# A change to a kernel

A Trainium2 kernel in Tile. Each change is traced through the code before it is run; then its result is given, and at the end why.

## The inputs

From the reference program:

~~~python
D_MODEL = 1024
BATCH = 1
SEQ = 512
DEPTH = 2
N_MIXERS = 4
EPS = 1e-6
Q_BLOCK = 128
D_FF = 4 * D_MODEL
DSA_HEADS = 8
DSA_HEAD_DIM = D_MODEL // DSA_HEADS
IDX_HEADS = 8
IDX_DIM = 64
TOPK_MAX = 256
DSA_IN = 3 * D_MODEL + IDX_HEADS * IDX_DIM + IDX_DIM + IDX_HEADS
CONV_WIDTH = 31
MLA_HEADS = 16
MLA_Q_LORA = 384
MLA_KV_LORA = 256
MLA_NOPE = 64
MLA_ROPE = 32
MLA_V = 64
ROPE_THETA = 10000.0
MLA_IN = MLA_Q_LORA + MLA_KV_LORA + MLA_ROPE
GDN_HEADS = 8
GDN_DK = 128
GDN_DV = 128
GDN_CONV = 4
GDN_CHUNK = 64
GDN_HK = GDN_HEADS * GDN_DK
GDN_HV = GDN_HEADS * GDN_DV
GDN_IN = 2 * GDN_HK + 2 * GDN_HV + 2 * GDN_HEADS
_first_inputs = first_inputs
_narrow_inputs = first_inputs
N_EVEN = (DEPTH + 1) // 2
N_ODD = DEPTH // 2
NORM_EPS = 1e-6
RG_WIDTH = D_MODEL
RG_HEADS = 8
RG_HEAD_DIM = RG_WIDTH // RG_HEADS
RG_CONV = 4
RG_C = 8.0
RG_CONV_LEFT = 2
SC_WIDTH = D_MODEL
SC_CONV = 3
SC_CONV_LEFT = 1
EVEN_IN = 2 * RG_WIDTH + 4 * SC_WIDTH
EVEN_MIX = RG_WIDTH + SC_WIDTH
def setup_inputs(seed=0):
    out = dict(first_inputs(seed))
    for name, value in second_inputs(seed + 1).items():
        if name != "x":
            out[name + "_2"] = value
    return out
def setup_inputs(seed=0):
    import zlib
    import numpy as np
    out = dict(_drawn_inputs(seed))
    spreads = {}
    factors = {'even_norm_post_2': 2.693,
     'rg_conv_b_2': 8.0,
     'rg_gate_b_2': 8.0,
     'odd_norm_post_2': 3.616,
     'gla_norm_g_2': 3.165}
    for name, (base, spread) in spreads.items():
        noise = np.random.default_rng([zlib.crc32(name.encode()), seed]).standard_normal(out[name].shape)
        drawn = base * np.exp(spread * noise) if base else spread * noise
        out[name] = __import__('jax').numpy.asarray(drawn.astype(out[name].dtype))
    for name, factor in factors.items():
        out[name] = (out[name] * factor).astype(out[name].dtype)
    return out
~~~

## The kernel

This version passes the check below. Parts that the changes do not touch are left out, as marked.

~~~python
from contextlib import ExitStack
import concourse.bass as bass
import concourse.tile as tile
from concourse import mybir
from concourse._compat import with_exitstack
F32 = mybir.dt.float32
F32R = mybir.dt.float32r
U32 = mybir.dt.uint32
AF = mybir.ActivationFunctionType
ALU = mybir.AluOpType
PSUM = bass.MemoryType.PSUM
P = 128
NT = 512
KD = 8
EPS = 1e-6
NEG = -1e30
GONE = -3e38
TOPK = 128
TAPS = 31
NF = 64
WIN = 126
STEP = WIN - 30
NDFT = 3 * P + 2 * STEP
RAW = 7
SEQ = [tuple(_s) for _s in ("x0 x1 x2 z0 z1 x3 z2 z3 z4 x4 z5 z6 z7 x5 g0 x6 g1 x7 " + " ".join(f"g{_m}" for _m in range(2, 8))).split()]
SEQ = [(_a, int(_b)) for _a, _b in SEQ]
VEC = {}
# ... lines 28 to 36 left out
NVEC = _n
NEED = 16
@with_exitstack
def tile_model(ctx, tc, xT, wall, gwall, vecs, opost, wglr, bglr, wdw, dft, out):
    nc = tc.nc
    act, dve, pool, pe = nc.scalar, nc.vector, nc.gpsimd, nc.tensor
    NCH = wall.shape[0]
    ctx.enter_context(tc.manual_schedule())
    const = ctx.enter_context(tc.tile_pool(name="const", bufs=1))
    stage = ctx.enter_context(tc.tile_pool(name="stage", bufs=1))
    ring = ctx.enter_context(tc.tile_pool(name="ring", bufs=1))
    big = ctx.enter_context(tc.tile_pool(name="big", bufs=1))
    ps = ctx.enter_context(tc.tile_pool(name="ps", bufs=1, space=PSUM))
    R = 3
    AHEAD = 4
    RGH, XAB, DCH, HDH, TKH, FIN = 0.5, 4, 2, 1.3, 1.5, 0.8
    PQ = 2
    XCUTS, WCUTS = [(0, 1), (1, 2), (2, 4), (4, 6), (6, 8)], {1: 256, 2: 512, 4: 768, 6: 1024}
    HEAT, NHEAT = 128, 10
    YF = (1, 2)
    YU, YA, YB = (1, 1), (2, 3), (4, 3)
    CUTS = [(dve, 3, 8), (act, 0, 2), (dve, 2, 3)]
    DIRECT, TG = 1, 0.6
    HS = 1
    AT, AV, ATH, ATW = 3, 5, 2, 3
    def psum(tag, name):
        n = {"mm": 3, "a": 2, "b": 2, "c": 1}[tag]
        return ps.tile([P, NT], F32, tag=tag, name=name, bufs=n)
    st = {"split": 0, "dma": 0, "lo": [dve], "own": None, "credit": 0.0, "rot": 0}
    staged, ready = {}, {}
    def dma_to(p):
        while st["dma"] <= min(p, NCH - 1):
            j = st["dma"]
            t = stage.tile([P, 1024], F32, tag="stg", name="stg", bufs=AHEAD)
            nc.sync.dma_start(t, wall[j])
            staged[j] = t
            st["dma"] += 1
    def slot(pool_, n):
        return [pool_.tile([P, 1024], F32R, tag=t, name=t, bufs=n) for t in ("whi", "wlo")]
    def split_to(i):
        while st["split"] <= min(i, NCH - 1):
            c = st["split"]
            dma_to(c + AHEAD - 1)
            src = staged.pop(c)
            own = st["own"](c) if st["own"] else None
            hi, lo = own or slot(ring, R)
            eng = st["lo"][c % len(st["lo"])]
            act.activation(hi, src, AF.Copy)
            eng.tensor_tensor(out=lo, in0=src, in1=hi, op=ALU.subtract)
            ready[c] = (hi, lo)
            st["split"] += 1
    cur = [0]
    def weights(ahead=None):
        i = cur[0]
        cur[0] += 1
        split_to(i + (R - 1 if ahead is None else ahead))
        return ready.pop(i)
    bg = []
    WAIT = 1
# ... lines 96 to 119 left out
    def drain():
        while bg:
            step()
    def mac(o, hi, lo, k, w, xh, xl, first, last, ns=slice(0, NT)):
        pe.matmul(o, lhsT=hi[:, w], rhs=xh[:, k, ns], start=first, stop=False)
        pe.matmul(o, lhsT=hi[:, w], rhs=xl[:, k, ns], start=False, stop=False)
        pe.matmul(o, lhsT=lo[:, w], rhs=xh[:, k, ns], start=False, stop=last)
    def chunk(o, xh, xl, hook=0, wt=None, ks=range(KD), ns=slice(0, NT), mid=None):
        hi, lo = wt or weights()
        for k in ks:
            mac(o, hi, lo, k, slice(k * P, (k + 1) * P), xh, xl, k == 0, k == KD - 1, ns)
            if mid and k == 3:
                mid()
            if k % 2 and hook:
                step(hook)
    HALVES = [slice(0, 64), slice(64, P)]
    HT = [slice(0, NT // 2), slice(NT // 2, NT)]
    def kouter2(xh, xl, lag, feed, after, tick=lambda: None, finish=None):
        outs = [None, None]
        tags = [("mm", "mm", "mm", "c"), ("a", "a", "b", "b")]
        wp = {}
        def part(half, k, n):
            hi, lo = wp[k]
            w = slice((n % 2) * 256, (n % 2) * 256 + 256)
            mac(outs[half][n // 2][:, w], hi, lo, k, slice(n * P, (n + 1) * P), xh, xl, k == 0 and n % 2 == 0, k == KD - 1 and n % 2 == 1, HT[half])
# ... lines 145 to 165 left out
    vec = const.tile([P, NVEC], F32, name="vec")
    nc.sync.dma_start(vec[:, :NEED], vecs[:, :NEED])
    def V(name, i=0, n=1):
        o = VEC[name] + i
        return vec[:, o:o + n]
    warm = const.tile([P, 1], F32, name="warm")
    dve.memset(warm, 0.0)
    act.activation(warm, warm, AF.Copy)
    h = big.tile([P, KD, NT], F32, name="h")
    XH = big.tile([P, KD, NT], F32R, name="XH")
    XL = big.tile([P, KD, NT], F32R, name="XL")
    w01 = [stage.tile([P, 1024], F32, tag="stg", name="stg", bufs=AHEAD) for c in range(2)]
    at = 0
# ... lines 179 to 185 left out
    rs = const.tile([P, NT], F32, name="rs")
# ... lines 187 to 189 left out
    for _ in range(NHEAT):
        pe.matmul(hot[:, :HEAT], lhsT=heat[:, :P], rhs=heat, start=True, stop=True)
    ident = const.tile([P, P], F32, name="ident")
    dve.memset(ident, 1.0)
    pool.affine_select(ident, ident, pattern=[[-1, P]], compare_op=ALU.is_equal, fill=0.0, base=0, channel_multiplier=1)
    onesc = const.tile([P, 1], F32, name="onesc")
    dve.memset(onesc, 1.0 / 1024)
    eps = const.tile([P, 1], F32, name="eps")
# ... lines 198 to 200 left out
    rs2 = const.tile([P, NT], F32, name="rs2")
    sacc = const.tile([P, NT], F32, name="sacc")
    sacc2 = const.tile([P, NT], F32, name="sacc2")
    tmp_pool = [None]
    def tmp(name="t"):
        return tmp_pool[0].tile([P, NT], F32, tag="t", name=name, bufs=tmp_pool[1])
    def operand(k, g, ts=slice(0, NT), eng=dve):
        act.activation(XH[:, k, ts], h[:, k, ts], AF.Copy, scale=g)
        if eng is pool:
            t = tmp("hg")
            pool.tensor_scalar(t[:, ts], h[:, k, ts], g, None, op0=ALU.mult)
            pool.tensor_tensor(out=XL[:, k, ts], in0=t[:, ts], in1=XH[:, k, ts], op=ALU.subtract)
        else:
            dve.scalar_tensor_tensor(XL[:, k, ts], h[:, k, ts], g, XH[:, k, ts].bitcast(F32), op0=ALU.mult, op1=ALU.subtract)
    def add_sq(k, src, acc, scale=1.0, eng=pool):
        if k == 0:
            act.activation(acc, src, AF.Square, scale=scale)
        else:
            t = tmp("sq")[:, :src.shape[-1]]
            act.activation(t, src, AF.Square, scale=scale)
            eng.tensor_tensor(out=acc, in0=acc, in1=t, op=ALU.add)
    def prime(func):
        act.activation(warm, warm, func)
    def means(m, acc, col, scale_col, js=range(4)):
        for j in js:
            pe.matmul(m[:, col + j:col + j + 1], lhsT=acc[:, j * P:(j + 1) * P], rhs=scale_col, start=True, stop=True)
    def spread(dst, cols, js=range(4), tag="c"):
        b = psum(tag, "spread")
        for j in js:
            pe.transpose(b[:, j * P:(j + 1) * P], cols[:, j:j + 1].to_broadcast([P, P]), ident)
        s = slice(js[0] * P, (js[-1] + 1) * P)
        act.activation(dst[:, s], b[:, s], AF.Copy)
    def small(name):
        return const.tile([P, 4], F32, tag="small", name=name, bufs=6)
    def rsqrt_cols(dst, src):
        s = small("sd")
        n = src.shape[-1]
        act.activation(s[:, :n], src, AF.Sqrt, bias=eps)
        dve.reciprocal(dst, s[:, :n])
    rc = const.tile([P, 4], F32, name="rc")
    def stats(acc):
        m = psum("c", "mean")
        means(m, acc, 0, onesc)
        rsqrt_cols(rc, m[:, 0:4])
    def new_h(k, g):
        operand(k, g)
        add_sq(k, h[:, k, :], sacc)
    def split(dh, dl, src):
        act.activation(dh, src, AF.Copy)
        dve.tensor_tensor(out=dl, in0=src, in1=dh, op=ALU.subtract)
    with ExitStack() as d1:
        dp = d1.enter_context(tc.tile_pool(name="dsa", bufs=1))
        tmp_pool[:] = [dp, 5]
        kT = dp.tile([P, 8, NT], F32, name="kT")
        vS = dp.tile([P, 4, 1024], F32, name="vS")
        mb = [dp.tile([P, (j + 1) * P], F32, name=f"mb{j}") for j in range(4)]
        rT = dp.tile([P, 4], F32, name="rT")
        wiT = dp.tile([P, 4, 8], F32, name="wiT")
        ones64 = dp.tile([64, 64], F32, name="ones64")
# ... lines 260 to 263 left out
        at = 0
# ... lines 265 to 274 left out
        pre = d2.enter_context(tc.tile_pool(name="pre", bufs=1))
        qi = pre.tile([P, 8, NT], F32R, name="qi")
        qf = pre.tile([P, 4, NT], F32, name="qf")
        score = [None] + [pre.tile([P, (j + 1) * P], F32, name=f"score{j}") for j in range(1, 4)]
        work = [None] + [pre.tile([P, (j + 1) * P], F32, name=f"work{j}") for j in range(1, 4)]
        kiH = pre.tile([P, NT], F32R, name="kiH")
        kiL = pre.tile([P, NT], F32R, name="kiL")
        m8 = pre.tile([P, 8], F32, name="m8")
        kw = pre.tile([P, NT], F32, name="kw")
# ... lines 284 to 301 left out
        def qsplit(m):
            for i, (a, b) in enumerate((HALVES, HALVES[::-1])):
                act.activation(qi[a, 2 * m + i, :], qf[a, m, :], AF.Copy)
                dve.tensor_tensor(out=qi[b, 2 * m + i, :], in0=qf[a, m, :], in1=qi[a, 2 * m + i, :].bitcast(F32), op=ALU.subtract)
# ... lines 306 to 392 left out
        ap = d1.enter_context(tc.tile_pool(name="att", bufs=1))
        OH = ap.tile([P, KD, NT], F32R, name="OH")
        OL = ap.tile([P, KD, NT], F32R, name="OL")
        sc = 128 ** -0.5
        heads = []
        def attend():
# ... lines 399 to 401 left out
            def logits(u):
# ... lines 403 to 407 left out
                mx = ap.tile([P, 1], F32, tag="mx", name="mx", bufs=4)
                dve.tensor_tensor_reduce(lm[:, :w], l[:, :w], mb[j], 1.0, GONE, op0=ALU.add, op1=ALU.max, accum_out=mx)
                nm = ap.tile([P, 1], F32, tag="nm", name="nm", bufs=4)
                dve.tensor_scalar(nm, mx, -sc, None, op0=ALU.mult)
                pr = ap.tile([P, NT], F32, tag="pr", name="pr", bufs=AT + 1)
                sm = ap.tile([P, 1], F32, tag="sm", name="sm", bufs=4)
                act.activation(pr[:, :w], lm[:, :w], AF.Exp, scale=sc, bias=nm, accum_out=sm)
                ri = ap.tile([P, 1], F32, tag="ri", name="ri", bufs=4)
# ... lines 416 to 418 left out
            def transp(u):
                hd, j = u
                pr = live[u]
                t = psum("b", "pT")
                for s in range(j + 1):
                    pe.transpose(t[:, s * P:(s + 1) * P], pr[:, s * P:(s + 1) * P], ident)
                pt = ap.tile([P, NT], F32, tag="pt", name="pt", bufs=AV - AT + 1)
                act.activation(pt[:, :(j + 1) * P], t[:, :(j + 1) * P], AF.Copy)
                live[u] = pt
            def pv(u):
                hd, j = u
                pt = live.pop(u)
                if j == 1:
                    onow[hd] = psum("c", "o")
                    pv((hd, 0))
                o = onow[hd]
                for s in range(j + 1):
                    pe.matmul(o[:, j * P:(j + 1) * P], lhsT=vS[:, s, hd * P:(hd + 1) * P], rhs=pt[:, s * P:(s + 1) * P], start=s == 0, stop=s == j)
                if j == 3:
                    split(OH[:, hd, :], OL[:, hd, :], o)
                    heads.append(hd)
# ... lines 440 to 452 left out
        for m in range(8):
            o = psum("mm", "q")
            chunk(o, XH, XL, hook=ATH if m else 0)
            q = dp.tile([P, NT], F32, tag="q", name="q", bufs=3)
# ... lines 457 to 460 left out
        def need(k):
            while k not in heads:
                step()
# ... lines 464 to 489 left out
    def mlp(after, halves=False):
        with ExitStack() as e:
            mp = e.enter_context(tc.tile_pool(name="mlp", bufs=1))
            tmp_pool[:] = [mp, 8]
            UH = mp.tile([P, KD, NT], F32R, name="UH")
            UL = mp.tile([P, KD, NT], F32R, name="UL")
            acc = mp.tile([P, KD, NT], F32, name="acc")
            ones = mp.tile([P, P], F32R, name="ones")
            sh = mp.tile([P, NT], F32R, name="sh")
            sl = mp.tile([P, NT], F32R, name="sl")
# ... lines 500 to 545 left out
    with ExitStack() as e:
        cp = e.enter_context(tc.tile_pool(name="conv", bufs=1))
        tmp_pool[:] = [cp, 6]
        y = cp.tile([P, KD, NT], F32, name="y")
        cd = cp.tile([P, NDFT], F32, name="cd")
# ... lines 551 to 557 left out
        WC = DIRECT * P
        Wf = [cp.tile([P, 1024 - WC], F32, name=f"Wf{i}") for i in range(2)]
        sS = cp.tile([P, NT], F32, name="sS")
        E1 = cp.tile([P, NT], F32, name="E1")
        dsum = sacc2
        ones128 = cp.tile([P, P], F32, name="ones128")
        pool.memset(ones128, 1.0 / P)
        ud = [cp.tile([P, TAPS - 1 + NT], F32, name=f"ud{m}") for m in range(DIRECT)]
        for t in ud:
            pool.memset(t[:, 0:TAPS - 1], 0.0)
        def first():
# ... lines 569 to 575 left out
            for i in range(2):
# ... lines 577 to 581 left out
                yield
        def centre(m, ts, last=False):
            ym = y[:, m, ts]
            dve.tensor_tensor(out=ym, in0=ym, in1=sS[:, ts], op=ALU.subtract)
            eng = dve if last else pool
            if m == DIRECT:
                act.activation(dsum[:, ts], ym, AF.Copy)
                act.activation(sacc[:, ts], ym, AF.Square)
            else:
                eng.tensor_tensor(out=dsum[:, ts], in0=dsum[:, ts], in1=ym, op=ALU.add)
                t = tmp("sq")
                act.activation(t[:, ts], ym, AF.Square)
                eng.tensor_tensor(out=sacc[:, ts], in0=sacc[:, ts], in1=t[:, ts], op=ALU.add)
        def conv(m, u, half, lag=0):
# ... lines 596 to 598 left out
            NW = 3 * P
# ... lines 600 to 602 left out
            uT = cp.tile([WIN, NW], F32, tag="uT", name="uT", bufs=2)
# ... lines 604 to 610 left out
            for i in range(2):
                q = cp.tile([P, NW], F32, tag="pq", name="pq", bufs=6)
# ... lines 613 to 659 left out
        def gate_half(m, o, ts=slice(0, NT)):
            w = ts.stop - ts.start
            t2 = tmp("t2")
            dve.tensor_tensor(out=t2[:, :w], in0=o[:, :w], in1=rs[:, ts], op=ALU.mult)
            sg = tmp("sg")
            act.activation(sg[:, :w], t2[:, :w], AF.Sigmoid, bias=V("bpw1", 8 + m))
            sgs[m] = sg
        def lin_half(m, o, ts=slice(0, NT), half=None):
# ... lines 668 to 670 left out
            if not half and m >= DIRECT:
                ud.append(cp.tile([P, TAPS - 1 + NT], F32, tag="u", name="u", bufs=4))
# ... lines 673 to 679 left out
        rc2 = cp.tile([P, 4], F32, name="rc2")
# ... lines 681 to 718 left out
        PACE = (1, 1)
        norms = [norm(0), norm(1)]
        def ln_a(m, ts):
            ym = y[:, m, ts]
            dve.tensor_tensor(out=ym, in0=ym, in1=rs2[:, ts], op=ALU.mult)
            dve.tensor_tensor(out=ym, in0=ym, in1=E1[:, ts], op=ALU.subtract)
        def ln_b(m, ts):
            ym = y[:, m, ts]
            z = tmp("z")
            sg = tmp("sg")
            act.activation(sg[:, ts], ym, AF.Sigmoid, scale=V("lng", m), bias=V("lnb", m))
            act.activation(z[:, ts], ym, AF.Identity, scale=V("lng", m), bias=V("lnb", m))
            zz[m] = (z, sg)
        def ln_c(m, ts):
            z, sg = zz[m]
            dve.tensor_tensor(out=z[:, ts], in0=z[:, ts], in1=sg[:, ts], op=ALU.mult)
        def ln_d(m, ts):
            z, sg = zz.pop(m)
            act.activation(XH[:, m, ts], z[:, ts], AF.Copy)
            eng = pool if m % 2 else dve
            eng.tensor_tensor(out=XL[:, m, ts], in0=z[:, ts], in1=XH[:, m, ts], op=ALU.subtract)
# ... lines 740 to 772 left out
        def advance(half, k):
            while fed[half] <= min(k + 2, KD - 1):
                if half in started:
                    next(norms[half], None)
                else:
                    step("all")
        outs = [None, None]
        def finish(half, n, o):
            for q in (n - 1, n):
                w = slice((q % 2) * 256, (q % 2) * 256 + 256)
                hn = h[:, q, HT[half]]
                dve.scalar_tensor_tensor(hn, o[:, w], V("bpw2", q), hn, op0=ALU.add, op1=ALU.add)
                operand(q, V("gmlp", 8 + q), HT[half], dve if q % 2 else pool)
        def after(half, k, outs):
            if (half, k) == (0, 0):
                split_to(c0 + 16 + 7)
            elif (half, k) == (1, 0):
                st["own"] = None
                st["lo"] = [dve]
            elif half and k in (5, 6):
                split_to(c0 + 16 + 3 + k)
        kouter2(XH, XL, 5, advance, after, lambda: step("all"), finish)
    gfe = const.tile([P, 8], F32, name="gfe")
    dve.tensor_tensor(out=gfe, in0=V("gfin", 0, 8), in1=V("epre", 0, 8), op=ALU.mult)
    def after_last(m):
        operand(m, gfe[:, m:m + 1])
        add_sq(m, h[:, m, :], sacc)
        add_sq(m, h[:, m, :], sacc2, scale=V("gfin", m))
    mlp(after_last, True)
    with ExitStack() as e:
        ep = e.enter_context(tc.tile_pool(name="even", bufs=1))
        tmp_pool[:] = [ep, 4]
        sz = ep.tile([P, KD, NT], F32, name="sz")
        NH = ep.tile([P, KD, NT], F32R, name="NH")
        NL = ep.tile([P, KD, NT], F32R, name="NL")
        cx = ep.tile([P, 16], F32, name="cx")
        ncx = ep.tile([P, 16], F32, name="ncx")
        e2 = ExitStack()
        gp = e2.enter_context(tc.tile_pool(name="rg", bufs=1))
        def softplus_neg():
            lam = V("rlam", 0, 16)
            al = gp.tile([P, 16], F32, name="al")
            act.activation(al, lam, AF.Abs)
            ex = gp.tile([P, 16], F32, name="ex")
            act.activation(ex, al, AF.Exp, scale=-1.0)
            de = gp.tile([P, 16], F32, name="de")
            dve.tensor_scalar(de, ex, 2.0, None, op0=ALU.add)
            dve.reciprocal(de, de)
            s = gp.tile([P, 16], F32, name="s1")
            dve.tensor_tensor(out=s, in0=ex, in1=de, op=ALU.mult)
            s2 = gp.tile([P, 16], F32, name="s2")
            dve.tensor_tensor(out=s2, in0=s, in1=s, op=ALU.mult)
            pl = gp.tile([P, 16], F32, name="pl")
# ... lines 826 to 830 left out
            mn = gp.tile([P, 16], F32, name="mn")
# ... lines 832 to 835 left out
        def comb_a():
            m = psum("c", "mean")
            means(m, sacc, 0, onesc)
            means(m, sacc2, 4, onesc)
            rsqrt_cols(rc, m[:, 0:4])
            t, r2 = small("t"), small("r2")
            dve.tensor_tensor(out=t, in0=rc, in1=rc, op=ALU.mult)
            dve.tensor_tensor(out=t, in0=m[:, 4:8], in1=t, op=ALU.mult)
            rsqrt_cols(r2, t)
            dve.tensor_tensor(out=r2, in0=r2, in1=rc, op=ALU.mult)
            comb["r2"] = r2
        comb = {}
        def comb_b():
            spread(rs2, comb["r2"])
            spread(rs, rc, tag="b")
        xas, zas, gw = {}, set(), {}
        def gate_split():
            t = gw.pop("st")
            wh = gp.tile([P, 1024], F32R, tag="gwh", name="gwh", bufs=1)
            wl = gp.tile([P, 1024], F32R, tag="gwl", name="gwl", bufs=1)
            act.activation(wh, t, AF.Copy)
            pool.tensor_tensor(out=wl, in0=t, in1=wh, op=ALU.subtract)
            gw["w"] = (wh, wl)
        def gate_load(g):
            t = gp.tile([P, 1024], F32, tag="gst", name="gst", bufs=1)
            nc.sync.dma_start(t, gwall[g])
            gw["st"] = t
        front = {}
        def taps(m):
            xa = xas.pop(m)
            u = gp.tile([P, NT], F32, tag="ua", name="ua", bufs=2)
            w0 = VEC["rcw"] + m * 4
            act.activation(u, xa[:, 0:NT], AF.Identity, scale=vec[:, w0:w0 + 1], bias=V("rcb", m))
            for k in range(1, 4):
                dve.scalar_tensor_tensor(u, xa[:, k:k + NT], vec[:, w0 + k:w0 + k + 1], u, op0=ALU.mult, op1=ALU.add)
            front[m] = [u]
        def halves(m):
            uh = gp.tile([P, NT], F32R, tag="uah", name="uah", bufs=2)
            ul = gp.tile([P, NT], F32R, tag="ual", name="ual", bufs=2)
            split(uh, ul, front[m][0])
            front[m] += [uh, ul]
        def rg(m):
# ... lines 878 to 888 left out
            for d in range(2):
                for g in range(2):
# ... lines 891 to 893 left out
                    pe.matmul(o, lhsT=wh[:, w], rhs=uh, start=True, stop=False)
                    pe.matmul(o, lhsT=wh[:, w], rhs=ul, start=False, stop=False)
                    pe.matmul(o, lhsT=wl[:, w], rhs=uh, start=False, stop=True)
                    s = gp.tile([P, NT], F32, tag="ri", name="ri", bufs=4)
                    act.activation(s, o, AF.Sigmoid, bias=V("rgb", m * 4 + d * 2 + g))
                    si[d, g] = s
                    yield
# ... lines 901 to 910 left out
            for d in range(2):
                t = gp.tile([P, NT], F32, tag="th", name="th", bufs=2)
                act.activation(t, si[d, 0], AF.Tanh, scale=cx[:, 2 * m + d:2 * m + d + 1])
                th.append(t)
                pool.tensor_tensor(out=si[d, 1], in0=si[d, 1], in1=u, op=ALU.mult)
# ... lines 916 to 918 left out
            for d in range(2):
                a = gp.tile([P, NT], F32, tag="aa", name="aa", bufs=2)
                act.activation(a, si[d, 0], AF.Exp, scale=ncx[:, 2 * m + d:2 * m + d + 1])
                act.activation(si[d, 0], a, AF.Square)
                dve.scalar_tensor_tensor(th[d], si[d, 0], 1.0, th[d], op0=ALU.add, op1=ALU.mult)
                aa.append(a)
            yield
            for d in range(2):
                act.activation(th[d], th[d], AF.Sqrt)
                dve.tensor_tensor(out=th[d], in0=si[d, 1], in1=th[d], op=ALU.mult)
                hh = si[d, 0]
# ... lines 930 to 939 left out
        def normal(ks):
            ts = []
            for k in ks:
                ts.append(tmp("hn"))
                dve.scalar_tensor_tensor(ts[-1], h[:, k, :], gfe[:, k:k + 1], rs2, op0=ALU.mult, op1=ALU.mult)
            for k, t in zip(ks, ts):
                act.activation(NH[:, k, :], t, AF.Copy)
            for k, t in zip(ks, ts):
                dve.tensor_tensor(out=NL[:, k, :], in0=t, in1=NH[:, k, :], op=ALU.subtract)
# ... lines 949 to 967 left out
        def put_xa(m, o, raw):
            xa = gp.tile([P, NT + 3], F32, tag="xa", name="xa", bufs=XAB)
            pool.memset(xa[:, 0:2], 0.0)
            pool.memset(xa[:, NT + 2:], 0.0)
            if raw:
                dve.tensor_tensor(out=xa[:, 2:NT + 2], in0=o, in1=rs2, op=ALU.mult)
            else:
                act.activation(xa[:, 2:NT + 2], o, AF.Copy)
            xas[m] = xa
            bg.append(rg(m))
        def do_za(m, raw, mid):
            o = psum("mm" if m else "a", "za")
            if raw:
                chunk(o, XH, XL, hook=RGH, mid=mid)
                t = tmp("zt")
                dve.tensor_tensor(out=t, in0=o, in1=rs2, op=ALU.mult)
                o = t
            else:
                chunk(o, NH, NL, hook=RGH)
            sg = tmp("sg")
            act.activation(sg, o, AF.Sigmoid)
            dve.tensor_tensor(out=sz[:, m, :], in0=o, in1=sg, op=ALU.mult)
            zas.add(m)
        cvs = [sacc, sacc2]
        def do_b(m):
            o = psum("mm", "gc")
            chunk(o, NH, NL, hook=RGH)
            gcs = tmp("gc")
            act.activation(gcs, o, AF.Copy)
            o = psum("mm", "xb")
            chunk(o, NH, NL, hook=RGH)
            cpad = ep.tile([P, NT + 2], F32, tag="cpad", name="cpad", bufs=2)
# ... lines 1000 to 1003 left out
            w0 = VEC["scw"] + m * 3
            act.activation(cv, cpad[:, 0:NT], AF.Copy, scale=vec[:, w0:w0 + 1])
            for k in (1, 2):
                dve.scalar_tensor_tensor(cv, cpad[:, k:k + NT], vec[:, w0 + k:w0 + k + 1], cv, op0=ALU.mult, op1=ALU.add)
# ... lines 1008 to 1011 left out
            chunk(o, NH, NL, hook=RGH)
            sg = tmp("sg")
            act.activation(sg, o, AF.Sigmoid)
            dve.tensor_tensor(out=cv, in0=o, in1=cv, op=ALU.mult)
# ... lines 1016 to 1018 left out
        NORM = {3: (0, 1), 4: (2, 3), 5: (4, 5), 6: (6, 7)}
# ... lines 1020 to 1024 left out
        BH, BL = NH, NL
        wob = []
        for m in range(8):
# ... lines 1028 to 1030 left out
            if m == 1:
                drain()
                e2.close()
                wp2 = e.enter_context(tc.tile_pool(name="wo2", bufs=1))
                fp = e.enter_context(tc.tile_pool(name="wo", bufs=1))
                tmp_pool[:] = [fp, 6]
                acc = fp.tile([P, KD, NT], F32, name="acc")
# ... lines 1038 to 1043 left out
        def add_a(m, o, ts):
            a = acc[:, m, ts]
            dve.tensor_tensor(out=a, in0=o, in1=a, op=ALU.add)
            add_sq(m, a, sacc[:, ts], eng=dve if m == 7 else pool)
        wts = {}
        for m in range(5):
            if m == 3:
# ... lines 1051 to 1053 left out
                st["lo"] = [pool]
                prime(AF.Sqrt)
            o = psum("mm", "woa")
            chunk(o, BH, BL, wt=weights(3 if m > 2 else 2))
            add_a(m, o, slice(0, NT))
        def norm_a(half):
            js = range(2 * half, 2 * half + 2)
            mt = psum("b", "mean")
            means(mt, sacc, 0, onesc, js)
            rsqrt_cols(rc[:, js[0]:js[1] + 1], mt[:, js[0]:js[1] + 1])
        def norm_b(half):
            spread(rs, rc, range(2 * half, 2 * half + 2), "b")
        def next_x(m, ts):
            t = tmp("yn")
            dve.scalar_tensor_tensor(t[:, ts], acc[:, m, ts], V("epost", m), rs[:, ts], op0=ALU.mult, op1=ALU.mult)
            dve.tensor_tensor(out=h[:, m, ts], in0=h[:, m, ts], in1=t[:, ts], op=ALU.add)
        def next_op(m, ts):
            operand(m, V("opre", m), ts)
            add_sq(m, h[:, m, ts], sacc[:, ts])
        fed = [0, 0]
        def feed(half, k):
            while fed[half] <= min(k + 1, KD - 1):
                i = fed[half]
                if i == 0:
                    next_x(0, HT[half])
                if i + 1 < KD:
                    next_x(i + 1, HT[half])
                next_op(i, HT[half])
                fed[half] += 1
# ... lines 1083 to 1100 left out
        def after(half, k, outs):
# ... lines 1102 to 1111 left out
            if half and k == KD - 2:
# ... lines 1113 to 1115 left out
                odd["op"] = eo.enter_context(tc.tile_pool(name="odd", bufs=1))
                odd["e2"] = ExitStack()
                odd["gp"] = odd["e2"].enter_context(tc.tile_pool(name="gla", bufs=1))
                odd["qs"] = [ExitStack(), ExitStack()]
                for i in (1, 0):
                    qp = odd["qs"][i].enter_context(tc.tile_pool(name=f"qk{i}", bufs=1, side="right"))
                    odd[i] = [qp.tile([P, 4, NT], F32, name=f"{n}{i}") for n in ("qk", "qkb")]
                raw(0, outs)
        tk = []
        def tick():
            tk.append(1)
            if len(tk) == 7:
                feed(0, 2)
                feed(0, 3)
                norm_b(1)
                feed(1, 0)
        def raw(half, outs):
            for q in range(4):
                dst = odd[q % 2][0][:, 2 * (q // 2):2 * (q // 2) + 2, HT[half]]
                src = outs[half][q].rearrange("p (a b) -> p a b", a=2)
                if q % 2:
                    dve.tensor_copy(dst, src)
                else:
                    act.activation(dst, src, AF.Copy)
        raw(1, kouter2(XH, XL, 3, feed, after, tick))
    with eo as e:
        op, e2, gp = odd["op"], odd["e2"], odd["gp"]
        tmp_pool[:] = [op, 6]
        vS = gp.tile([P, 4, 1024], F32, name="vS2")
        def qkt(hd, back, key):
            return odd[hd // 2][back][:, 2 * key + hd % 2, :]
        lrT = sacc2
        rT = gp.tile([P, 4], F32, name="rT2")
        e3 = ExitStack()
        dec = e3.enter_context(tc.tile_pool(name="dec", bufs=1))
        wgf = [dec.tile([P, NT], F32, tag="ex", name="ex", bufs=8) for d in range(2)]
# ... lines 1152 to 1157 left out
        MID, END = (63, 64), (127, 0)
        Sm = []
        for d in range(2):
            mf = gp.tile([P, P], F32, name=f"mf{d}")
# ... lines 1162 to 1164 left out
            mk.append(mf.bitcast(U32)[:, None, :].to_broadcast([P, 4, P]))
            t = dec.tile([P, P], F32, name=f"cum{d}")
            c = mf[:, MID[d]:MID[d] + 1]
            pool.tensor_tensor(out=t, in0=mf, in1=c.to_broadcast([P, P]), op=ALU.subtract)
            pool.tensor_copy(t[:, MID[d]:MID[d] + 1], c)
            cum.append(t)
            t = gp.tile([P, 4, P], F32, name=f"Sm{d}")
            pool.memset(t, 0.0)
            Sm.append(t)
        ones256 = gp.tile([P, 1], F32, name="ones256")
        pool.memset(ones256, 1.0 / 256)
        lro = psum("mm", "lr")
        hi, lo = weights()
        for k in range(KD):
            ks = slice(k * P, (k + 1) * P)
            if k:
                pe.matmul(lro[0:96], lhsT=hi[:, k * P:k * P + 96], rhs=XL[:, k, :], start=False, stop=False)
            pe.matmul(lro, lhsT=hi[:, ks], rhs=XH[:, k, :], start=k == 0, stop=k == KD - 1)
            if not k:
                pe.matmul(lro[0:96], lhsT=hi[:, 0:96], rhs=XL[:, k, :], start=False, stop=False)
        wg = dec.tile([P, 2, NT], F32R, name="wg")
        for d in range(2):
            act.activation(wg[:, d, :], wgf[d], AF.Copy)
            dve.tensor_tensor(out=wg[64:96, d, :], in0=wgf[d][64:96], in1=wg[64:96, d, :].bitcast(F32), op=ALU.subtract)
        bgr = dec.tile([P, NT], F32R, name="bgr")
# ... lines 1190 to 1192 left out
        one = dec.tile([P, P], F32R, name="one")
        act.activation(one, onesc.to_broadcast([P, P]), AF.Copy, scale=1024.0)
        stats(sacc)
        act.activation(rT, rc, AF.Copy)
        GA = 1.0 / 16
        E = {}
        gam = {}
        qs = 128 ** -0.5
        lrs = dec.tile([P, NT], F32R, name="lrs")
        la, ex = {}, {}
        vdone = []
        def decays():
            spread(rs, rc)
            dve.tensor_tensor(out=lrT, in0=lro, in1=rs, op=ALU.mult)
            act.activation(lrs, lrT, AF.Copy)
# ... lines 1208 to 1215 left out
            for t, d in tiles:
                z = psum("b", "z")
                pe.matmul(z, lhsT=lrs[:, t * P:(t + 1) * P], rhs=wg[:, d, :], start=True, stop=False)
                pe.matmul(z, lhsT=one[HALVES[d], :], rhs=bgr[HALVES[d], :], start=False, stop=True)
                az = dec.tile([P, NT], F32, tag="ex", name="ex", bufs=8)
                l = dec.tile([P, NT], F32, name=f"la{t}{d}")
                act.activation(az, z, AF.Abs)
                dve.tensor_scalar(l, z, -1.0, 0.0, op0=ALU.mult, op1=ALU.max)
                act.activation(az, az, AF.Exp, scale=-1.0)
                la[t, d], ex[t, d] = l, az
                yield
            for i, (t, d) in enumerate(tiles):
                act.activation(ex[t, d], ex[t, d], AF.Ln, bias=1.0)
                dve.tensor_tensor(out=la[t, d], in0=la[t, d], in1=ex[t, d], op=ALU.add)
                if i % 2:
# ... lines 1231 to 1233 left out
            for hd in range(4):
                for d in (1, 0):
                    c = psum("a", "cum")
                    for t in range(4):
                        pe.matmul(c[:, t * P:(t + 1) * P], lhsT=la[t, d][:, hd * P:(hd + 1) * P], rhs=cum[d], start=True, stop=True)
                    C4 = c.rearrange("p (a b) -> p a b", a=4)
                    mid, end = slice(MID[d], MID[d] + 1), slice(END[d], END[d] + 1)
                    here, there = (slice(0, 3), slice(1, 4))[::1 if d == 0 else -1]
                    gm = gp.tile([P, 4], F32, name=f"gm{hd}{d}")
# ... lines 1243 to 1245 left out
                    eq = dec.tile([P, NT], F32, tag="ex", name="ex", bufs=8)
                    ek = dec.tile([P, NT], F32, tag="ex", name="ex", bufs=8)
                    act.activation(eq, c, AF.Exp, scale=-GA)
                    act.activation(ek, c, AF.Exp, scale=GA)
                    act.activation(gm, gm, AF.Exp, scale=-GA)
                    dve.memset(eq.rearrange("p (a b) -> p a b", a=4)[:, :, mid], 1.0)
                    pool.memset(ek.rearrange("p (a b) -> p a b", a=4)[:, :, mid], 1.0)
# ... lines 1253 to 1257 left out
        def head(hd):
# ... lines 1259 to 1261 left out
            U = {}
            for d in range(2):
                qt, kt = E[hd, d]
                s = psum("b", "gsc")
                for p in range(4):
                    pp = slice(p * P, (p + 1) * P)
                    pe.matmul(s[:, pp], lhsT=kt[:, pp], rhs=qt[:, pp], start=True, stop=True)
                dve.copy_predicated(Sm[d], mk[d], s.rearrange("p (a b) -> p a b", a=4))
            Sc = hp.tile([P, 4, P], F32, tag="Sc", name="Sc", bufs=2)
            pool.tensor_tensor(out=Sc, in0=Sm[0], in1=Sm[1], op=ALU.add)
            yield
            while kb:
# ... lines 1274 to 1277 left out
            for d in range(2):
                kt = E[hd, d][1]
                t = psum("b", "ktT")
                for p in order[d]:
                    pp = slice(p * P, (p + 1) * P)
                    pe.transpose(t[:, pp], kt[:, pp], ident)
                k_ = hp.tile([P, NT], F32, tag="kTs", name="kTs", bufs=3)
                sl = slice(0, 3 * P) if d == 0 else slice(P, 4 * P)
# ... lines 1286 to 1289 left out
            Z = [None, None]
            for i in range(3):
                kp = psum("b", "kv")
                for d in range(2):
                    p = order[d][i]
                    pe.matmul(kp[:, d * 256:(d + 1) * 256], lhsT=kts[d][:, p * P:(p + 1) * P], rhs=vS[:, p, hd * 256:(hd + 1) * 256], start=True, stop=True)
                for d in range(2):
                    p = order[d][i]
                    gm = gam[hd, d]
                    kd = kp[:, d * 256:(d + 1) * 256]
                    zt = hp.tile([P, 256], F32, tag="Z", name="Z", bufs=4)
# ... lines 1301 to 1306 left out
                    ut = hp.tile([P, 256], F32, tag="U", name="U", bufs=12)
                    act.activation(ut, zt, AF.Copy, scale=gm[:, p:p + 1])
                    U[d, p + 1 if d == 0 else p - 1] = ut
                if i == 2:
                    kb.clear()
                    kvd.append(hd)
                yield
            while busy:
                yield WAIT
            busy.append(hd)
            for _ in range(2 if hd == 3 else 0):
                yield
            os_ = []
            sq = tmp("osq")
            for eh in range(2):
                o = psum("a", "go")
                ec = slice(hd * 256 + eh * P, hd * 256 + (eh + 1) * P)
                eu = slice(eh * P, (eh + 1) * P)
                for p in range(4):
                    pp = slice(p * P, (p + 1) * P)
                    pe.matmul(o[:, pp], lhsT=vS[:, p, ec], rhs=Sc[:, p, :], start=True, stop=False)
                    if p > 0:
                        pe.matmul(o[:, pp], lhsT=U[0, p][:, eu], rhs=E[hd, 0][0][:, pp], start=False, stop=p == 3)
                    if p < 3:
                        pe.matmul(o[:, pp], lhsT=U[1, p][:, eu], rhs=E[hd, 1][0][:, pp], start=False, stop=True)
                add_sq(eh, o, sq)
                os_.append(o)
                if eh:
                    live.remove(hd)
                yield
            yield
            for _ in range(2 if hd == 3 else 0):
                yield
            m = psum("c", "om")
            means(m, sq, 0, ones256)
            rh = small("rh")
            rsqrt_cols(rh, m[:, 0:4])
            yield
            ri = tmp("ori")
            spread(ri, rh)
            yield
            while 2 * hd + 1 not in sr:
                yield WAIT
            on = []
            for eh in range(2):
                t = tmp("on")
                dve.scalar_tensor_tensor(t, os_[eh], V("glg", eh), ri, op0=ALU.mult, op1=ALU.mult)
                on.append(t)
            busy.clear()
            yield
            for eh in range(2):
                m = 2 * hd + eh
                (dve if hd == 3 else pool).tensor_tensor(out=sr[m], in0=on[eh], in1=sr[m], op=ALU.mult)
                done.append(m)
            yield
        done = []
        kvd = []
        busy = []
        kb = []
        live = []
        sr = {}
        bg.append(decays())
        for g in range(2):
            acc = [psum(t, f"v{i}") for i, t in enumerate(("mm", "b", "b", "c") if g else ("mm", "mm", "a", "a"))]
            for c in range(4):
                hi, lo = weights()
                for kk in range(2):
# ... lines 1374 to 1376 left out
                    for t in range(4):
                        xs = slice(t * P, (t + 1) * P)
                        pe.matmul(acc[t], lhsT=XH[:, k, xs], rhs=wh, start=k == 0, stop=False)
                        pe.matmul(acc[t], lhsT=XH[:, k, xs], rhs=wl, start=False, stop=False)
                        pe.matmul(acc[t], lhsT=XL[:, k, xs], rhs=wh, start=False, stop=k == KD - 1)
                    step(DCH)
            for t in range(4):
                dst = vS[:, t, g * 512:(g + 1) * 512]
                if t % 2:
                    dve.tensor_scalar(dst, acc[t], rT[:, t:t + 1], None, op0=ALU.mult)
                else:
                    act.activation(dst, acc[t], AF.Copy, scale=rT[:, t:t + 1])
            vdone.append(g)
        drain()
        e3.close()
        e4 = ExitStack()
        hp = e4.enter_context(tc.tile_pool(name="heads", bufs=1))
# ... lines 1394 to 1397 left out
        def tosplit():
            for m in range(8):
                while m not in done or free_k[0] < m:
                    yield WAIT
                split(XH[:, m, :], XL[:, m, :], sr[m])
                ready_k.append(m)
                yield
        def turn(m):
            t = psum("mm", "hT")
            for b in range(4):
                bs = slice(b * P, (b + 1) * P)
                pe.transpose(t[:, bs], h[:, m, bs], ident)
            act.activation(h[:, m, :], t, AF.Copy)
        for m in range(8):
# ... lines 1412 to 1415 left out
            for k in range(KD):
# ... lines 1417 to 1419 left out
                if k % 2:
                    step(HDH if m or k > HS else 0)
            z = tmp("rz")
            dve.tensor_tensor(out=z, in0=o, in1=rs, op=ALU.mult)
            sg = hp.tile([P, NT], F32, tag="sr", name="sr", bufs=8)
            act.activation(sg, z, AF.Sigmoid)
            pool.tensor_tensor(out=sg, in0=z, in1=sg, op=ALU.mult)
            sr[m] = sg
            turn(m)
        w0 = cur[0]
# ... lines 1430 to 1432 left out
        def mac_t(o, wt, k, t, n=slice(0, NT)):
            hi, lo = wt
            w = slice((k % 2) * NT + n.start, (k % 2) * NT + n.stop)
            xs = slice(t * P, (t + 1) * P)
            pe.matmul(o, lhsT=XH[:, k, xs], rhs=hi[:, w], start=k == 0, stop=False)
            pe.matmul(o, lhsT=XH[:, k, xs], rhs=lo[:, w], start=False, stop=False)
            pe.matmul(o, lhsT=XL[:, k, xs], rhs=hi[:, w], start=False, stop=k == KD - 1)
        wt = {}
        for c in range(3):
            wt[0, c] = weights(2 - c)
        o0 = [psum("mm", "wod") for t in range(3)]
        for k in range(KD - 2):
            while k not in ready_k:
                step()
            if k == 1:
# ... lines 1448 to 1450 left out
                lp = odd["qs"][0].enter_context(tc.tile_pool(name="late", bufs=1, side="right"))
# ... lines 1452 to 1471 left out
        yp = e2.enter_context(tc.tile_pool(name="yout", bufs=1))
        yo = yp.tile([P, 4, 1024], F32, name="yo")
        junk = yp.tile([P, NT], F32, name="junk")
        ssq = yp.tile([P, 4, 4], F32, name="ssq")
        def evac(t, i, o, c0, c1):
            act.activation(junk[:, :c1 - c0], o, AF.Square, accum_out=ssq[:, t, i:i + 1])
            dve.tensor_tensor(out=yo[:, t, c0:c1], in0=o, in1=gob[c0 // NT][:, c0 % NT:c0 % NT + c1 - c0], op=ALU.mult)
        def partial(t, i):
            s = ssq[:, t, :]
            if i:
                dve.scalar_tensor_tensor(s[:, 0:1], s[:, i:i + 1], 1.0 / 1024, s[:, 0:1], op0=ALU.mult, op1=ALU.add)
            else:
                dve.tensor_scalar(s[:, 0:1], s[:, 0:1], 1.0 / 1024, EPS, op0=ALU.mult, op1=ALU.add)
        def fin(t, n, cuts):
            s = ssq[:, t, :]
            act.activation(s[:, n - 1:n], s[:, n - 1:n], AF.Sqrt, scale=1.0 / 1024, bias=s[:, 0:1])
            dve.reciprocal(s[:, 3:4], s[:, n - 1:n])
            for eng, b0, b1 in cuts:
                yt = yo[:, t, b0 * P:b1 * P].rearrange("p (a b) -> p a b", a=b1 - b0)
# ... lines 1491 to 1493 left out
                else:
                    act.activation(yt, yt, AF.Copy, scale=s[:, 3:4])
                    pool.tensor_tensor(out=yt, in0=yt, in1=ht, op=ALU.add)
            for eng, b0, b1 in cuts:
# ... lines 1498 to 1541 left out
def _layout(a):
# ... lines 1543 to 1545 left out
    def cols(w, c0, c1):
        for c in range(c0, c1, P):
            chunks.append(w[:, c:c + P].reshape(KD, P, P).transpose(1, 0, 2).reshape(P, 1024))
    def rows(w, c0, c1):
        for c in range(c0, c1, 512):
            for k in range(0, KD, 2):
                chunks.append(w[k * P:(k + 2) * P, c:c + 512].reshape(2, P, 512).transpose(1, 0, 2).reshape(P, 1024))
    def mlp(i):
        w1, w2 = f("mlp_w1")[i], f("mlp_w2")[i]
        for g in range(4):
            cols(w1, g * 1024, (g + 1) * 1024)
            cols(w2[g * 1024:(g + 1) * 1024], 0, 1024)
# ... lines 1558 to 1565 left out
    def krows(w):
        for k in range(KD):
            chunks.append(w[k * P:(k + 1) * P, :1024])
# ... lines 1569 to 1592 left out
    def put(name, v):
        v = np.asarray(v).reshape(-1, P).T
        vec[:, VEC[name]:VEC[name] + v.shape[1]] = v
# ... lines 1596 to 1612 left out
    put("bgl", f("gla_b_gate_2")[0])
    put("glg", f("gla_norm_g_2")[0])
    vec[0:64, VEC["ikg"]] = f("dsa_idx_k_g")[0]
    vec[0:64, VEC["ikb"]] = f("dsa_idx_k_b")[0]
# ... lines 1617 to 1637 left out
def kernel(**inputs):
# ... lines 1639 to 1645 left out
    args = {n: nc.dram_tensor(n, a.shape, _mybir.dt.from_np(a.dtype), kind="ExternalInput").ap() for n, a in arrays.items()}
    args["out"] = nc.dram_tensor("out", (P, 4, 1024), F32, kind="ExternalOutput").ap()
# ... lines 1648 to 1653 left out
~~~

## The check

Each version is built for the chip and then run in the instruction-level simulator with its race detector on. The run must end, and the outputs must be finite and agree with the reference within bounds. A version can fail by a data race, a semaphore race, a deadlock, NaN or inf, wrong values, a read of memory that it has not written, or a refusal by the build. The simulator fills memory that was never written with NaN and refuses most reads of bytes that still belong to an earlier tile. Tile gives a tile its slot at its first write; tiles of one tag take their slots in the order in which the code first writes them, while other ready work may be reordered; a deadlock over slots is found when the kernel is built. The race detector takes semaphore waits and drains, with what follows from them, as order. Queue order serves between TensorE's matmuls and transposes, except in the row-tile case below; on another engine it does not order a compute instruction's write after an earlier compute instruction's read, whatever the distance. It also counts as data races, when nothing orders them, two engines on one PSUM bank and 32-partition quadrant, reads included; two matmuls from different row tiles of one tiling mode into one bank and quadrant; and two Pool instructions in which different Q7 cores both read or both write the same 16 partitions, the cores being counted from each operand's start partition. A wait on an engine's compute instruction covers its earlier compute instructions. Most reads of SBUF or PSUM bytes last written under another tensor's name are refused, padding included.

## Change 1, to the kernel above

~~~diff
--- before.py
+++ after.py
@@ -1171,8 +1171,6 @@
             t = gp.tile([P, 4, P], F32, name=f"Sm{d}")
             pool.memset(t, 0.0)
             Sm.append(t)
-        ones256 = gp.tile([P, 1], F32, name="ones256")
-        pool.memset(ones256, 1.0 / 256)
         lro = psum("mm", "lr")
         hi, lo = weights()
         for k in range(KD):
@@ -1316,49 +1314,48 @@
             busy.append(hd)
             for _ in range(2 if hd == 3 else 0):
                 yield
-            os_ = []
-            sq = tmp("osq")
-            for eh in range(2):
-                o = psum("a", "go")
-                ec = slice(hd * 256 + eh * P, hd * 256 + (eh + 1) * P)
-                eu = slice(eh * P, (eh + 1) * P)
-                for p in range(4):
-                    pp = slice(p * P, (p + 1) * P)
-                    pe.matmul(o[:, pp], lhsT=vS[:, p, ec], rhs=Sc[:, p, :], start=True, stop=False)
-                    if p > 0:
-                        pe.matmul(o[:, pp], lhsT=U[0, p][:, eu], rhs=E[hd, 0][0][:, pp], start=False, stop=p == 3)
-                    if p < 3:
-                        pe.matmul(o[:, pp], lhsT=U[1, p][:, eu], rhs=E[hd, 1][0][:, pp], start=False, stop=True)
-                add_sq(eh, o, sq)
-                os_.append(o)
-                if eh:
+            os_ = [psum("a", "go") for _ in range(2)]
+            ss = small("ss")
+            dv = slice(hd * 256, (hd + 1) * 256)
+            outs = [os_[p // 2][:, (p % 2) * 256:(p % 2) * 256 + 256] for p in range(4)]
+            for p in range(4):
+                pp = slice(p * P, (p + 1) * P)
+                o = outs[p]
+                pe.matmul(o, lhsT=Sc[:, p, :], rhs=vS[:, p, dv], start=True, stop=False)
+                if p > 0:
+                    pe.matmul(o, lhsT=E[hd, 0][0][:, pp], rhs=U[0, p], start=False, stop=p == 3)
+                if p < 3:
+                    pe.matmul(o, lhsT=E[hd, 1][0][:, pp], rhs=U[1, p], start=False, stop=True)
+                act.activation(tmp("osq")[:, :256], o, AF.Square, accum_out=ss[:, p:p + 1])
+                if p == 3:
                     live.remove(hd)
-                yield
-            yield
-            for _ in range(2 if hd == 3 else 0):
-                yield
-            m = psum("c", "om")
-            means(m, sq, 0, ones256)
+                if p % 2:
+                    yield
+            yield
             rh = small("rh")
-            rsqrt_cols(rh, m[:, 0:4])
-            yield
-            ri = tmp("ori")
-            spread(ri, rh)
+            act.activation(rh, ss, AF.Sqrt, scale=1.0 / 256, bias=eps)
+            dve.reciprocal(rh, rh)
+            on = [tmp("on") for _ in range(2)]
+            for p in range(4):
+                w = on[p // 2][:, (p % 2) * 256:(p % 2) * 256 + 256]
+                if p % 2:
+                    dve.tensor_scalar(w, outs[p], rh[:, p:p + 1], None, op0=ALU.mult)
+                else:
+                    act.activation(w, outs[p], AF.Copy, scale=rh[:, p:p + 1])
+            busy.clear()
             yield
             while 2 * hd + 1 not in sr:
                 yield WAIT
-            on = []
+            for _ in range(2 if hd == 3 else 1):
+                yield
             for eh in range(2):
-                t = tmp("on")
-                dve.scalar_tensor_tensor(t, os_[eh], V("glg", eh), ri, op0=ALU.mult, op1=ALU.mult)
-                on.append(t)
-            busy.clear()
-            yield
-            for eh in range(2):
+                t = psum("c", "onT")
+                for p in range(4):
+                    pe.transpose(t[:, p * P:(p + 1) * P], on[p // 2][:, (p % 2) * 256 + eh * P:(p % 2) * 256 + eh * P + P], ident)
                 m = 2 * hd + eh
-                (dve if hd == 3 else pool).tensor_tensor(out=sr[m], in0=on[eh], in1=sr[m], op=ALU.mult)
+                dve.scalar_tensor_tensor(sr[m], t, V("glg", eh), sr[m], op0=ALU.mult, op1=ALU.mult)
                 done.append(m)
-            yield
+                yield
         done = []
         kvd = []
         busy = []
~~~

### Trace

1. The diff, hunk by hunk.
 - Hunk 1 removes `ones256` ([P,1], pool `gp`) and its memset.
 - Hunk 2, first part: `os_` becomes two "a" banks allocated together. `outs[p]` is a 256-column half of a bank, with tokens on partitions. The matmul operands are swapped. `ss` is a [P,4] "small" tile filled by `accum_out`, and `osq` becomes a scratch output.
 - Hunk 2, middle: `means`, `rsqrt_cols` and `spread` leave. `rh` comes from Sqrt and reciprocal. Two `on` tiles (tag "t") are written by ScalarE and VectorE, and `busy.clear()` now precedes the wait on `sr`.
 - Hunk 2, last part: each `eh` makes four transposes into a "c" bank, then one VectorE instruction multiplies into `sr[m]`, with a yield per `eh`.

2. Removal of `ones256`. The only printed reader was `means(m, sq, 0, ones256)`, which leaves too. The hidden lines cannot be searched. `eps` is a const tile already used as `bias=eps` in `rsqrt_cols`, so it is written earlier. Nothing printed dangles.

3. Matmul algebra. Before, `lhsT=vS[:, p, ec], rhs=Sc[:, p, :]` gave out[e, t] = sum_s v[s,e]·Sc[s,t]. Now `lhsT=Sc[:, p, :], rhs=vS[:, p, dv]` gives out[t, e] with 256 values of e. Sc is [128,4,128], so lhsT is 128x128. `dv` for hd=3 is 768:1024, inside vS's 1024. The state term has lhsT `E[hd,0][0][:, pp]` as [dk,t] and rhs `U[0,p]` as [dk,256], the declared shape of `ut`. The sum is the same, transposed, with the same operand tiles as before.

4. Do the accumulation flags break a half bank? Bank os_[0] holds p=0 at 0:256 and p=1 at 256:512.
 - p=0: Sc start=True; U[1,0] start=False, stop=True.
 - p=1: Sc start=True clears the bits of the whole bank, as the Trainium skill's PSUM page states, but leaves the data. Group 0 is finished, so nothing later adds to columns 0:256. U[0,1] and U[1,1] follow, the last with stop=True.
 - p=2 is like p=1, in bank os_[1]. p=3: start, then U[0,3] with `stop=p == 3`, and no U[1,3].
 The U keys needed are (0,1..3) and (1,0..2). The producer stores `p + 1` for d=0 and `p - 1` for d=1 over three chunks in each direction, which gives exactly those. Groups never overlap in one bank, so this holds.

5. Is there a bank conflict between engines? ScalarE squares outs[0] while TensorE's next instruction writes outs[1] in the same bank and quadrants. That would collide if nothing ordered it. Both are slices of one tile, and Tile's bank tracker serializes every pair of two engines on one bank within a tensor. The same question arises in the evacuation: ScalarE reads outs[0] and VectorE reads outs[1]. Read against read in one bank also counts as a collision, and the tracker covers any same-bank pair. The order is a chain in code order (Square 0, matmul p=1, Square 1, and so on), so no cycle forms.

6. `accum_out=ss[:, p:p+1]`. Is `ss` read before it is written, or added to unwritten bytes? Each column receives one Square's output. `evac` uses `accum_out=ssq[...]` and the softmax uses `sm` in the same form; the ScalarE table page describes the accumulator output as the sum of one ACTIVATE's results along the free dim. After p=3 all four columns exist. `act.activation(rh, ss, AF.Sqrt, scale=1.0 / 256, bias=eps)` gives sqrt(sum/256 + eps), the old mean over 256 values of e plus eps. Column p belongs to token block p, with tokens on partitions, matching outs[p]. The in-place reciprocal has identical input and output, which is elementwise.

7. "small" slots: 6. Each head takes `ss`, held over the yields, and `rh`, whose readers all come before the next yield. `busy` admits one head to this part, so at most two are live. This closes.

8. "a" slots: 2. Head hd+1 may enter once `busy.clear()` has run. By then, all four Squares and all four evacuations of os_ are already in program order. The first writes of the next pair wait only on earlier instructions. Clearing `busy` before the `sr` wait is therefore safe for these banks.

9. Tag "t" slots: could held `on` tiles fill them? `tmp_pool` is last printed as `[op, 6]`; lines 1394 to 1397 are left out and may alter it. The `osq` scratch has no reader, and its release depends only on its single write. A head holds two `on` tiles from evacuation until its last transpose. With early clearing, heads can stack: one waiting head gives 2, a second gives 4, plus one `osq` and one `rz` make 6. A third waiting head would make 6 alone, and then `rz` would need a slot whose release comes later in the code, which is a deadlock.
 Pacing: the main loop calls `step(1.3)` four times per m, about 5 advances, fewer at m=0. A head needs one yield after Sc, some in the transposes, three for kv, two for output and more, so about ten advances. sr[1] exists after m=1, sr[3] after m=3, about ten advances per head. Three stacked heads would need roughly 25 advances before sr[1]; about ten are given. `step` is left out, so the exact count is not formed, but the margin is large.

10. "c" slot: 1. `t = psum("c", "onT")` has four transposes and one VectorE read, all before the yield, so no other generator can hold it in between. For eh=1 the bank waits for the eh=0 read, already in order. The old code used "c" for `om` and the spread in this phase. Whether hidden lines of the output projection keep a "c" accumulator open while head 3 runs cannot be seen; the printed accumulators are `psum("mm", "wod")`.

11. Transposed layout. Source `on[p // 2][:, (p % 2) * 256 + eh * P : ... + P]`: for p=3, eh=1 it is on[1] columns 384:512, written by VectorE as outs[3]. For p=0, eh=0 it is on[0] 0:128, written by ScalarE. Every column of both tiles is written: 0:256 and 256:512. The result t[:, pP:(p+1)P] is [e, token], F32 with an F32 identity. V("glg", eh) is per e on partitions, and sr[2hd+eh] is [e, 512 tokens]. The product equals o·r·g·sr as before.

12. Final instruction. VectorE reads one PSUM tensor, one SBUF tensor and an SBUF pointer scalar, and writes `sr[m]` over itself. One PSUM input is legal. GpSimd leaves this multiply, so it never meets PSUM. `sr[m]` was written by Pool, with both sr[2hd] and sr[2hd+1] present by `while 2 * hd + 1 not in sr`. `done.append(m)` follows the write, and `split` in `tosplit` reads afterwards with a tracked dependency. `live.remove(hd)` runs once, at p=3, after the last use of U.

13. Weighing. The algebra, flags, scratch tiles and layouts hold. The riskiest new access is ScalarE and VectorE evacuating two halves of one "a" bank beside the matmuls. It is closed by both halves being slices of one tile in `outs = [os_[p // 2][...]...]`. The remaining exposure is slot pressure on "t" or "c" in left-out lines. The forecast is a pass.

Verdict before the run: it passes the check (chance of passing: 86 in 100).

### Result

The version passed the check. It also gave the right result on a Trainium2 chip.

## Why change 1 passed

A near version deadlocked:

~~~text
DeadlockException: Deadlock detected!
Tile onT_13917 (needed by I-13918, InstMatmult from kernel.py::1354) is waiting for a slot of tag 'b' of pool 'ps' (bufs=2); all of that tag's slots are held by wod_13864, wod_13913.
If the tiles on a line above must be live at the same time, raise bufs= for their tag or give some of them another tag.
  line 1645, in kernel: with _tile.TileContext(nc) as tc:
~~~

From that version to this one:

~~~diff
--- before.py
+++ after.py
@@ -1350,5 +1350,5 @@
                 yield
             for eh in range(2):
-                t = psum("b", "onT")
+                t = psum("c", "onT")
                 for p in range(4):
                     pe.transpose(t[:, p * P:(p + 1) * P], on[p // 2][:, (p % 2) * 256 + eh * P:(p % 2) * 256 + eh * P + P], ident)
~~~

The place most exposed is the PSUM slot for the `onT` transposes. The near version differs in one line, `psum("b", "onT")`. Its message says that `onT_13917`, needed by an InstMatmult, waits for a slot of tag `b` (bufs=2) while `wod_13864` and `wod_13913` hold both.

The output-projection sums run through `stop=k == KD - 1`, so they need XH and XL for k = 7. `tosplit` makes those only once `m` is in `done`, and `done.append(m)` follows the read of `onT`. If the waiting tile belongs to head 3 (likely; the message names no head), the sums wait for data that `onT` must supply, while `onT` waits for their slots.

The passing line is `t = psum("c", "onT")`. Tag `c` has one slot. Each tile gets its four transposes and its `dve.scalar_tensor_tensor` read before the `yield`, so the slot is freed by instructions already issued. The removed code took `c` at this stage too, for `om` and for `spread(ri, rh)`. The lines that give `wod` tiles tag `b` are left out.

The rule comes from the message and `psum`: a tile kept across yields must not hold the slot that its own inputs need.

The trace in hindsight. The forecast was right. Step 10 reached the deciding place: it showed that tag `c` is taken and read without a yield between, but left open whether a projection sum holds `c`, because those lines are left out. It saw only `psum("mm", "wod")`; the message shows `wod` tiles on `b` as well. It could have used its own remark that the old code took `c` here. Step 13 ranked the shared "a" bank as riskiest, whereas the near version's failure was over slots. Step 9's advance counts are estimates resting on the left-out `step`, and its six slots on left-out lines 1394 to 1397. The pass settles both slot doubts for this build, not the estimates themselves.

To carry over. When a change adds a PSUM tile inside a generator interleaved with long accumulations, list which tags those accumulations hold and whether their remaining inputs depend on the new tile. Choose a tag whose holders are all released by instructions already issued.
